# A change to a kernel

A Trainium2 kernel in Tile. Each change is traced through the code before it is run; then its result is given, and at the end why.

## The inputs

From the reference program:

~~~python
D_MODEL = 2048
BATCH = 1
SEQ = 256
DEPTH = 1
DA_HEADS = 8
DA_HEAD_DIM = 64
DA_V_DIM = 2 * DA_HEAD_DIM
NSA_HEADS = 16
NSA_KV_GROUPS = 4
NSA_HEADS_PER_GROUP = NSA_HEADS // NSA_KV_GROUPS
NSA_HEAD_DIM = 64
CMP_BLOCK = 32
CMP_STRIDE = 16
CMP_HIDDEN = 256
SLC_BLOCK = 64
SLC_TOPK = 16
N_LOCAL_BLOCKS = 2
WINDOW = 512
Q_BLOCK = 128
REL_BUCKETS = 32
REL_MAX_DIST = 128
REL_HEADS = DA_HEADS + NSA_HEADS
PEER_HEADS = 8
PEER_NKEYS = 128
PEER_EXPERTS = PEER_NKEYS * PEER_NKEYS
PEER_KEY_DIM = 128
PEER_TOPK = 16
PEER_CHUNK = 128
DN_ALPHA = (2 * DEPTH) ** 0.25
DN_BETA = (8 * DEPTH) ** -0.25
LN_EPS = 1e-5
NEG = -1e30
FORCE_SCORE = 1e4
DA_QK_W = DA_HEADS * 2 * DA_HEAD_DIM
DA_V_W = DA_HEADS * DA_V_DIM
NSA_Q_W = NSA_HEADS * NSA_HEAD_DIM
NSA_KV_W = NSA_KV_GROUPS * NSA_HEAD_DIM
NSA_GATE_W = 3 * NSA_HEADS
IN_SIZES = (DA_QK_W, DA_QK_W, DA_V_W, NSA_Q_W, NSA_KV_W, NSA_KV_W, NSA_KV_W, NSA_KV_W, NSA_KV_W, NSA_KV_W, NSA_GATE_W, D_MODEL, D_MODEL)
~~~

The reference program's inputs, by name, type and shape:

~~~text
x: float32 [1, 256, 2048]
w_in: float32 [1, 2048, 9776]
da_lam_q: float32 [1, 2, 64]
da_lam_k: float32 [1, 2, 64]
da_subln_g: float32 [1, 128]
cmp_pe_k: float32 [1, 32, 64]
cmp_w1_k: float32 [1, 2048, 256]
cmp_w2_k: float32 [1, 256, 64]
cmp_pe_v: float32 [1, 32, 64]
cmp_w1_v: float32 [1, 2048, 256]
cmp_w2_v: float32 [1, 256, 64]
w_branch_da: float32 [1, 1024, 2048]
w_branch_nsa: float32 [1, 1024, 2048]
w_out: float32 [1, 2048, 2048]
ln1_g: float32 [1, 2048]
ln1_b: float32 [1, 2048]
peer_wq: float32 [1, 2048, 1024]
peer_subkey1: float32 [1, 128, 64]
peer_subkey2: float32 [1, 128, 64]
peer_u: float32 [1, 16384, 2048]
peer_v: float32 [1, 16384, 2048]
ln2_g: float32 [1, 2048]
ln2_b: float32 [1, 2048]
rel_bias: float32 [32, 24]
~~~

## The kernel

This version passes the check below. Parts that the changes do not touch are left out, as marked.

~~~python
import math
from contextlib import ExitStack
import numpy as np
import concourse.bass as bass
import concourse.tile as tile
from concourse import mybir
from concourse._compat import with_exitstack
F32 = mybir.dt.float32
F32R = mybir.dt.float32r
F16 = mybir.dt.float16
BF16 = mybir.dt.bfloat16
U32 = mybir.dt.uint32
I32 = mybir.dt.int32
AF = mybir.ActivationFunctionType
OP = mybir.AluOpType
AX = mybir.AxisListType
PSUM = bass.MemoryType.PSUM
DRAM = bass.MemoryType.DRAM
S = 256
D = 2048
KT = 16
HALF = 1024
ALPHA = 2.0 ** 0.25
EPS = 1e-5
BIG = 3.0e38
NEG = -1e30
NCB = 15
NCAND = 50
I2 = 128
GSCALE = 2.0 ** 14
GCOST = 1.05
WARM = 12
CHUNKS = (
    ("qd0", "T", 512), ("qd1", "T", 512), ("kd0", "T", 512), ("kd1", "T", 512),
    ("vd0", "N", 512), ("vd1", "N", 512), ("cc", "T", 512), ("kk", "T", 512),
    ("qn0", "T", 512), ("qn1", "T", 512), ("vm0", "N", 280), ("vm1", "N", 280),
    ("g0", "T", 512), ("g1", "T", 512), ("g2", "T", 512), ("g3", "T", 512),
    ("g4", "T", 512), ("g5", "T", 512), ("g6", "T", 512), ("g7", "T", 512),
)
CAND_SEGS = ((0, 1, 16), (1, 1, 8), (2, 1, 5), (3, 1, 4), (4, 1, 3), (5, 3, 2), (8, 8, 1))
def dap(t, offset, ap):
    return bass.AP(tensor=t.tensor, offset=t.offset + offset, ap=ap)
class Stream:
    def __init__(self, nc, pool, nraw, nsplit):
        self.nc = nc
        self.pool = pool
        self.nraw = nraw
        self.nsplit = nsplit
        self.jobs = []
        self.raw = {}
# ... lines 51 to 55 left out
        self.depth = 2
        self.share = False
    def add(self, src, width, kind="split", dest=None, into=None):
        self.jobs.append((src, width, kind, dest, into))
    def load_to(self, n):
        while self.loaded < min(n, len(self.jobs)):
            src, width, _, _, t = self.jobs[self.loaded]
            if t is None:
                t = self.pool.tile([128, HALF], F32, name="raw", bufs=self.nraw)
            self.nc.sync.dma_start(t[:, :width], src)
            self.raw[self.loaded] = t
            self.loaded += 1
    def split_upto(self, n, sub=None):
        sub = sub or self.nc.vector
        while self.split_to < min(n, len(self.jobs), self.cap or n):
            i = self.split_to
            self.load_to(i + 1)
            _, width, kind, dest, _ = self.jobs[i]
            raw = self.raw.pop(i)
            if kind == "split":
                his, los = [], []
                nb = 1 if width <= 512 else 2
                w = width // nb
                for b in range(nb):
                    hi = self.pool.tile([128, 512], F32R, name="hi", bufs=self.nsplit)
                    lo = self.pool.tile([128, 512], F32R, name="lo", bufs=self.nsplit)
                    r = raw[:, b * w:b * w + w]
                    self.nc.scalar.copy(hi[:, :w], r)
                    (self.nc.gpsimd if self.share and b else sub).tensor_tensor(lo[:, :w], r, hi[:, :w].bitcast(F32), op=OP.subtract)
                    his.append(hi[:, :w])
                    los.append(lo[:, :w])
                self.parts[i] = (his, los)
            elif kind == "dest":
                hv, lv = dest()
                self.nc.scalar.copy(hv, raw[:, :width])
                sub.tensor_tensor(lv, raw[:, :width], hv.bitcast(F32), op=OP.subtract)
                self.parts[i] = None
            else:
                self.parts[i] = (raw,)
            self.split_to += 1
    def take(self):
        i = self.pos
        self.pos += 1
        self.split_upto(i + 1)
        return self.parts.pop(i)
    def ahead(self):
        self.split_upto(self.pos + self.depth)
        self.load_ahead()
    def load_ahead(self):
        n, free = self.split_to, self.nraw
        while n < len(self.jobs) and (free or self.jobs[n][4] is not None):
            free -= self.jobs[n][4] is None
            n += 1
        self.load_to(n)
@with_exitstack
def block_kernel(ctx, tc, x, xT, w_in, rel_bias, onehot, lamq, lamk, subln_g, pe, w1, w2k, w2v, cmask,
                 wbda, wbnsa, wout, ln1_gT, ln1_bT, ln1_g, ln1_b, wq, subk, u, v, ln2_g, ln2_b, out):
    nc = tc.nc
    V, A, PE, GP = nc.vector, nc.scalar, nc.tensor, nc.gpsimd
    ctx.enter_context(tc.manual_schedule())
    const = ctx.enter_context(tc.tile_pool(name="const", bufs=1))
    stream = ctx.enter_context(tc.tile_pool(name="stream", bufs=3))
    dram = ctx.enter_context(tc.tile_pool(name="dram", bufs=1, space=DRAM))
    psctx = ExitStack()
    ps = psctx.enter_context(tc.tile_pool(name="ps", bufs=1, space=PSUM))
    W = Stream(nc, stream, 3, 6)
# ... lines 122 to 124 left out
    state = {"c": 0.0}
    def flush(every=False):
        for q in (deferred, late) if every else (deferred,):
            for f in q:
                f()
            q.clear()
    def step(fn, credit=1.0):
        part = W.take()
        flush()
        now, late[:] = list(late), []
        state["c"] = min(state["c"] + credit, 2.0)
        post = None
        while credit and slots and state["c"] > 0 and post is None:
            cost, pre, post = slots.pop(0)
            state["c"] -= cost
            if pre:
                pre()
        for f in now:
            f()
        W.ahead()
        fn(*(part or ()))
        if post:
            post()
    def drain():
        flush(True)
        while slots:
            _, pre, post = slots.pop(0)
            if pre:
                pre()
            if post:
                post()
            flush()
    def bg(cost, pre, post=None):
        slots.append((cost, pre, post))
    def bank(name, bufs):
        return ps.tile([128, 512], F32, name=name, bufs=bufs)
    def mm(o, a, b, start, stop):
        PE.matmul(o, a, b, start=start, stop=stop, skip_group_check=True)
    def mm_T(bk, his, los, mh, ml, k0, klast):
        for a, (h, l) in enumerate(zip(his, los)):
            k = k0 + a
            for cb in range(4):
                o = bk[cb // 2][:, 256 * (cb % 2):256 * (cb % 2) + 256]
                cs = slice(128 * cb, 128 * cb + 128)
                mm(o, h[:, cs], mh[:, k, :], k == 0 and cb % 2 == 0, False)
                mm(o, h[:, cs], ml[:, k, :], False, False)
                mm(o, l[:, cs], mh[:, k, :], False, k == klast)
    def mm_N(bk, his, los, sh, sl, k0, tiles, kfirst=0, klast=15):
        for a, (h, l) in enumerate(zip(his, los)):
            k = k0 + a
            for t in tiles:
                ts = slice(128 * t, 128 * t + 128)
                mm(bk[t], sh[:, k, ts], h, k == kfirst, False)
                mm(bk[t], sh[:, k, ts], l, False, False)
                mm(bk[t], sl[:, k, ts], h, False, k == klast)
    def halves(pair):
        return [[t[:, 0:512], t[:, 512:1024]] for t in pair]
    def identity(pool):
        t = pool.tile([128, 128], F32, name="ident")
        GP.memset(t, 0.0)
        GP.affine_select(out=t, in_=t, compare_op=OP.not_equal, fill=1.0, base=0,
                         pattern=[[-1, 128]], channel_multiplier=1)
        return t
    eps = const.tile([128, 1], F32, name="eps")
    V.memset(eps, EPS)
    bias_d = dram.tile([24, 383], F32, name="bias_d")
    h_d = dram.tile([128, 2, D], F32, name="h_d")
    act_d = dram.tile([I2 // 2, 128, 512], F32, name="act_d")
    pL = ExitStack()
    lp = pL.enter_context(tc.tile_pool(name="lp", bufs=1))
    ident = identity(lp)
    warm = bank("tp", 1)
    for _ in range(WARM):
        mm(warm[:, 0:128], ident, ident, True, True)
    pX = ExitStack()
    xp = pX.enter_context(tc.tile_pool(name="xp", bufs=1))
    pA = ExitStack()
    xhi = xp.tile([128, KT, S], F32R, name="xhi")
    xlo = xp.tile([128, KT, S], F32R, name="xlo")
    def x_job(k, n):
        W.add(dap(xT, k * S, [[KT * S, 128], [1, n * S]]), n * S, "dest",
              lambda: [t[:, k:k + n, :].rearrange("p a b -> p (a b)") for t in (xhi, xlo)],
              xraw[:, k * S:(k + n) * S])
        plan.append(("x", None, 0, 0, n // 4))
    xraw = lp.tile([128, KT * S], F32, name="gn")
    plan = []
    off = 0
    for name, form, width in CHUNKS:
        for j in range(8):
# ... lines 214 to 219 left out
            else:
                if name == "qd0" and j % 2 == 0:
                    x_job(2 * j, 4)
                W.add(dap(w_in, off, [[2 * width, 128], [1, 2 * width]]), 2 * width)
# ... lines 224 to 233 left out
    for n in range(4):
        for j in range(8):
            W.add(dap(wout, (n * 8 + j) * 128 * 1024, [[1024, 128], [1, 1024]]), 1024,
                  *(("dest", lambda j=j: hold[j]) if n == 3 and j < 6 else ()))
    for n in range(2):
        for j in range(8):
            W.add(dap(wq, (n * 8 + j) * 128 * 1024, [[1024, 128], [1, 1024]]), 1024,
                  *(("dest", lambda: hold["q"]) if n == 0 and j == 3 else ()))
    for i2 in range(I2):
        for j in range(2):
            W.add(dap(u, (2 * i2 + j) * 128 * 1024, [[1024, 128], [1, 1024]]), 1024)
    W.load_ahead()
    ap_ = pA.enter_context(tc.tile_pool(name="attn", bufs=1))
    early = lp.tile([128, 4096], F32, name="gd")
    relb = ap_.tile([64, 24], F32, name="relb")
# ... lines 249 to 253 left out
    def bias_mm():
        bps = bank("lg", 2)
        PE.matmul(bps[0:24, 0:383], relb, oneh, start=True, stop=True)
        deferred.append(lambda: V.tensor_copy(brow, bps[0:24, 0:383]))
# ... lines 258 to 262 left out
    def bcast(dst, src, n):
        GP.dma_start(dst, dap(src, 0, [[0, 128], [1, n]]))
    lq = early[:, 768:896]
    lk = early[:, 896:1024]
    gsub = ap_.tile([128, 128], F32, name="gsub")
# ... lines 268 to 270 left out
    cm = ap_.tile([128, 2, 2, NCB], F32, name="cm")
    GP.dma_start(cm, cmask)
    pet = ap_.tile([128, 2, 16], F32, name="pet")
    GP.dma_start(pet, pe)
    w2ks = ap_.tile([128, 2, 128], F32, name="w2ks")
    w2vs = ap_.tile([128, 2, 64], F32, name="w2vs")
# ... lines 277 to 279 left out
    nlam = ap_.tile([128, 1], F32, name="nlam")
    lsum = ap_.tile([128, 2], F32, name="lsum")
    lam_init = 0.8 - 0.6 * math.exp(0.0)
    def lam():
        V.tensor_tensor(lq, lq, lk, op=OP.mult)
        V.tensor_reduce(out=lsum, in_=lq.rearrange("p (a b) -> p a b", a=2), op=OP.add, axis=AX.X)
        A.activation(lsum, lsum, AF.Exp)
        V.tensor_tensor(nlam, lsum[:, 1:2], lsum[:, 0:1], op=OP.subtract)
        V.tensor_scalar(nlam, nlam, -lam_init, None, op0=OP.add)
    bg(1, lam)
    qdT = ap_.tile([128, 8, S], F32, name="qdT")
    kdT = ap_.tile([128, 8, S], F32, name="kdT")
    qs = [ap_.tile([128, 8, S], F32R, name=f"qs{i}") for i in range(2)]
    vd = ap_.tile([128, 2, 1024], F32, name="vd")
    khi = ap_.tile([128, 4, 2, S], F32R, name="khi")
    klo = ap_.tile([128, 4, 2, S], F32R, name="klo")
    vm = ap_.tile([128, 2, 560], F32, name="vm")
    cT = early[:, 1024:2048].rearrange("p (a s) -> p a s", a=4)
    AT = [early[:, 2048 + 1024 * i:2048 + 1024 * i + 960].rearrange("p (a g c) -> p a g c", a=16, g=4)
# ... lines 299 to 301 left out
    hidK = ap_.tile([128, 2, 4, NCB], F32, name="hidK")
    hidV = ap_.tile([128, 2, 4, 4, 32], F32, name="hidV")
    kcT = ap_.tile([128, 4, 2, 16], F32, name="kcT")
    vcb = ap_.tile([128, 4, 256], F32, name="vcb")
    on = lp.tile([128, 2, D], F32, name="r1")
# ... lines 307 to 309 left out
    gsig = ap_.tile([128, 2, 48], F32, name="gsig")
# ... lines 311 to 313 left out
    def evac_T(name, acc, *bs):
        for b in bs:
            src = acc[b].rearrange("p (a s) -> p a s", a=2)
            if name in ("qd0", "qd1"):
                k = 4 * int(name[2]) + 2 * b
# ... lines 319 to 331 left out
            elif name[0] == "g":
                nm = "gd" if name[1] < "4" else "gn"
                if nm not in gt:
                    gt[nm] = lp.tile([128, KT, S], F32, name=nm)
# ... lines 336 to 345 left out
            else:
                A.copy(cT[:, 2 * b:2 * b + 2, :], src)
        if name == "cc" and 1 in bs:
            for i, (kv, g) in enumerate([(kv, g) for kv in range(2) for g in range(4)]):
                slots.insert(i, (0.6, lambda kv=kv, g=g: build_AT(kv, g), None))
            for kv in range(2):
                slots.insert(8 + kv, (1.0, lambda kv=kv: split_AT(kv), None))
    def evac_N(name, width, acc):
        for t in range(2):
            dst = vd if name[1] == "d" else vm
            k = int(name[2]) * width
            A.copy(dst[:, t, k:k + width], acc[t][:, :width])
        if name == "vm1":
            A.activation(gsig, vm[:, :, 512:560], AF.Exp, scale=-1.0)
            V.tensor_scalar(gsig, gsig, 1.0, None, op0=OP.add)
            V.reciprocal(gsig, gsig)
    vb = []
    def split_v():
        t = ap_.tile([128, 4, 2, 512], BF16, name="vd")
        vb.extend(t[:, i, :, :] for i in range(3))
        vs = vm[:, :, 0:512]
        for i in range(3):
            A.copy(vb[i], vs)
            if i < 2:
                GP.tensor_tensor(vs, vs, vb[i], op=OP.subtract)
        w = gsig.rearrange("p t (h b) -> p t h b", b=3)[:, :, :, 1:3]
        V.tensor_scalar(w, w, 1.0 / GSCALE, None, op0=OP.mult)
    def build_AT(kv, g):
        src = cT[64 * (g % 2):64 * (g % 2) + 64, 2 * kv + g // 2, :]
        for jj in range(2):
            s = bass.AP(tensor=src.tensor, offset=src.offset + jj, ap=[list(src.ap[0]), [2, 16], [16, NCB]])
            V.tensor_tensor(AT[kv][64 * jj:64 * jj + 64, :, g, :], s,
                            pet[64 * jj:64 * jj + 64, kv, :, None].to_broadcast([64, 16, NCB]), op=OP.add)
    def split_AT(kv):
        if kv == 0:
            t = lp.tile([128, 4096], F32R, name="gn")
            views = [t[:, 960 * i:960 * i + 960].rearrange("p (a g c) -> p a g c", a=16, g=4) for i in range(4)]
            AThi.extend(views[0:2])
            ATlo.extend(views[2:4])
        A.copy(AThi[kv], AT[kv])
        GP.tensor_tensor(ATlo[kv], AT[kv], AThi[kv].bitcast(F32), op=OP.subtract)
    tbs = {}
    def load_tb(h):
        if h < 24 and h not in tbs:
            t = ap_.tile([128, S], F32, name="tb", bufs=4)
            GP.dma_start(t, dap(bias_d, h * 383, [[1, 128], [1, S]]))
            tbs[h] = t
    units = [("da", h) for h in range(8)] + [(br, h) for h in range(16) for br in ("slc", "win")]
    ust = {}
    def u_logits(un):
        kind, h = un
        st = ust.setdefault(un, {})
        if kind == "da":
# ... lines 399 to 401 left out
            for m in range(2):
                lg = bank("lg", 2)
                q = qdT[64 * m:64 * m + 64, h, :]
                k = kdT[64 * m:64 * m + 64, h, :]
                mm(lg[:, 0:256], q[:, 128:256], k, True, True)
                mm(lg[:, 256:384], q[:, 0:128], k[:, 0:128], True, True)
                st["lg"].append((lg[:, 0:256], lg[:, 256:384]))
        elif kind == "slc":
# ... lines 410 to 414 left out
            for i, kt in enumerate((khi, klo)):
                mm(late_, q[:, 128:256], kt[:, g, :, :], i == 0, i == 1)
            for i, kt in enumerate((khi, klo)):
                mm(early_[:, 0:256], q[:, 0:128], kt[:, g, :, 0:128], i == 0, i == 1)
            for i, br in enumerate(("slc", "win")):
                ust.setdefault((br, h), {})["lg"] = [(late_[:, 256 * i:256 * i + 256],
                                                      early_[:, 128 * i:128 * i + 128])]
    def u_softmax(un):
# ... lines 423 to 427 left out
        nm = ap_.tile([128, 4], F32, name="nm", bufs=3)
        sm = ap_.tile([128, 4], F32, name="sm", bufs=6)
        st["P"] = []
        for m, lg in enumerate(st["lg"]):
            P = ap_.tile([128, 384], F32, name="P", bufs=4)
# ... lines 433 to 439 left out
        rs = ap_.tile([128, 4], F32, name="rs", bufs=6)
        V.reciprocal(rs[:, 0:2 * n], sm[:, 0:2 * n])
        if kind == "da":
            c = ap_.tile([128, 2], F32, name="cda", bufs=3)
# ... lines 444 to 457 left out
    def u_trans(un):
        st = ust[un]
        tp = bank("tp", 1)
        P = st["P"][0]
        for b in range(3):
            PE.transpose(tp[:, 128 * b:128 * b + 128], P[:, 128 * b:128 * b + 128], ident)
        st["tp"] = tp
    def u_evac(un):
        st = ust[un]
        wt = ap_.tile([128, 384], F32, name="wt", bufs=3)
# ... lines 468 to 478 left out
    def u_pv(un):
# ... lines 480 to 484 left out
        else:
            n, c0 = 64, (0 if kind == "slc" else 256) + (h // 4) * 64
            hi, lo = st["wt"]
            terms = [(hi, vb[0]), (hi, vb[1]), (hi, vb[2]), (lo, vb[0]), (lo, vb[1])]
        pv = st["pv"] = bank("pv", 1)
        cs = slice(c0, c0 + n)
        blocks = [(pv[:, n:2 * n], slice(128 * kb, 128 * kb + 128), kb, kb == 0, kb == 1) for kb in range(2)]
        for o, ws, kb, first, last in blocks + [(pv[:, 0:n], slice(256, 384), 0, True, True)]:
            for i, (w, vv) in enumerate(terms):
                mm(o, w[:, ws], vv[:, kb, cs], first and i == 0, last and i == len(terms) - 1)
    def u_out(un):
        kind, h = un
        st = ust.pop(un)
        rs, pv = st["rs"], st["pv"]
        for t in range(2):
            r = rs[:, 1 - t:2 - t]
            if kind == "da":
                V.tensor_scalar(o_sb[:, t, h * 128:h * 128 + 128], pv[:, t * 128:t * 128 + 128], r, None, op0=OP.mult)
            else:
                d = n_sb[:, t, h * 64:h * 64 + 64]
                V.scalar_tensor_tensor(d, pv[:, t * 64:t * 64 + 64], r, d, op0=OP.mult, op1=OP.add)
# ... lines 506 to 508 left out
            def pre(k=k):
                if 0 <= k - 1 < n:
                    u_softmax(us[k - 1])
                if 0 <= k - 3 < n:
                    u_evac(us[k - 3])
                if 0 <= k - 5 < n:
                    u_out(us[k - 5])
            def post(k=k):
                if 0 <= k < n:
                    u_logits(us[k])
                if 0 <= k - 2 < n:
                    u_trans(us[k - 2])
                if 0 <= k - 4 < n:
                    u_pv(us[k - 4])
# ... lines 523 to 527 left out
    def da_finish():
        st = {}
        def squares(t):
            if t == 0:
                st["sq"] = ap_.tile([128, 2, 1024], F32, name="vd")
                st["ss"] = ap_.tile([128, 2, 8], F32, name="ss")
            sq = st["sq"][:, t, :]
            V.tensor_tensor(sq, o_sb[:, t, :], o_sb[:, t, :], op=OP.mult)
            V.tensor_reduce(out=st["ss"][:, t, :], in_=sq.rearrange("p (h e) -> p h e", h=8), op=OP.add, axis=AX.X)
        def rms():
            ss = st["ss"]
            A.activation(ss, ss, AF.Sqrt, scale=1.0 / 128.0, bias=eps)
            V.reciprocal(ss, ss)
            V.tensor_scalar(ss, ss, 1.0 - lam_init, None, op0=OP.mult)
        def scale(t):
            ov = o_sb[:, t, :].rearrange("p (h e) -> p h e", h=8)
            V.tensor_tensor(ov, ov, st["ss"][:, t, :, None].to_broadcast([128, 8, 128]), op=OP.mult)
            V.tensor_tensor(ov, ov, gsub[:, None, :].to_broadcast([128, 8, 128]), op=OP.mult)
# ... lines 546 to 549 left out
        bg(2, lambda: scale(1))
    def to_T(src, hi, lo):
        def part(b):
            tp = bank("tp", 1)
            for a in range(2):
                for t in range(2):
                    PE.transpose(tp[:, 256 * a + 128 * t:256 * a + 128 * t + 128],
                                 src[:, t, (2 * b + a) * 128:(2 * b + a) * 128 + 128], ident)
            def ev():
                tv = tp.rearrange("p (a s) -> p a s", a=2)
                A.copy(hi[:, 2 * b:2 * b + 2, :], tv)
                V.tensor_tensor(lo[:, 2 * b:2 * b + 2, :], tv, hi[:, 2 * b:2 * b + 2, :].bitcast(F32),
                                op=OP.subtract)
            deferred.append(ev)
# ... lines 564 to 578 left out
    def w1_evac():
        hid = early[0:60, 1024:1536].rearrange("p (k n) -> p k n", k=2)
        for kv in range(2):
            A.copy(hid[:, kv, :], hps[kv][0:60, 0:256])
        slots.insert(0, (1, None, lambda: w1_trans(hid)))
    def w1_trans(hid):
# ... lines 585 to 589 left out
        def ev():
            A.activation(hidK, tp[:, 0:120].rearrange("p (b g c) -> p b g c", b=2, g=4), AF.Gelu_apprx_tanh)
            hv = ap_.tile([128, 2, 60], F32, name="hv")
            A.activation(hv, tp[:, 120:240].rearrange("p (b n) -> p b n", b=2), AF.Gelu_apprx_tanh)
            for b in range(2):
                V.tensor_copy(hidV[:, b, :, :, 0:NCB],
                              hv[:, b, :].rearrange("p (g c) -> p g c", g=4)[:, :, None, :]
                              .to_broadcast([128, 4, 4, NCB]))
# ... lines 598 to 605 left out
        def ev():
            for o in range(2):
                here = slice(64 * o, 64 * o + 64)
                V.tensor_copy(kcT[here, :, o, 0:NCB], p[here, 0:60].rearrange("p (g c) -> p g c", g=4))
            for r in range(4):
                V.tensor_copy(vcb[32 * r:32 * r + 32, :, 64 * r:64 * r + 64],
                              p[32 * r:32 * r + 32, 64:320].rearrange("p (g d) -> p g d", g=4))
        deferred.append(ev)
    cst = {}
    def cmp_logits():
        lg = bank("lg", 2)
        for t in range(2):
            for hp in range(8):
                mm(lg[:, t * 256 + hp * 32:t * 256 + hp * 32 + 32],
                   qnT[:, hp // 4, hp % 4, t * 128:t * 128 + 128], kcT[:, hp // 2, :, :], True, True)
        cst["lg"] = lg.rearrange("p (t h c) -> p t h c", t=2, h=16)
    def cmp_softmax():
        Pc = ap_.tile([128, 2, 16, 32], F32, name="hidV")
        GP.memset(Pc, 0.0)
        mx = ap_.tile([128, 2, 16], F32, name="cmx")
# ... lines 626 to 635 left out
    def cmp_weights():
        Pc, mx = cst["P"], cst["r"]
        for t in range(2):
            p1 = Pc[:, t, :, 0:NCB]
            V.tensor_tensor(p1, p1, cm[:, t, 1, None, :].to_broadcast([128, 16, NCB]), op=OP.mult)
            V.tensor_reduce(out=mx[:, t, :], in_=p1, op=OP.add, axis=AX.X)
        V.tensor_scalar(mx, mx, 1e-30, None, op0=OP.max)
        V.reciprocal(mx, mx)
        for t in range(2):
            V.tensor_tensor(mx[:, t, :], mx[:, t, :],
                            gsig[:, t, :].rearrange("p (h b) -> p h b", b=3)[:, :, 0], op=OP.mult)
    def cmp_trans(t):
        tp = bank("tp", 1)
        for b in range(4):
            PE.transpose(tp[:, 128 * b:128 * b + 128],
                         cst["P"][:, t, 4 * b:4 * b + 4, :].rearrange("p a b -> p (a b)"), ident)
        def ev():
            cw = ap_.tile([128, 512], F32, name="cw")
            A.copy(cw, tp)
            cst["w"] = cw
        deferred.append(ev)
    def cmp_pv(t, b):
        pv = bank("pv", 1)
        for a in range(2):
            g = 2 * b + a
            mm(pv[:, 256 * a:256 * a + 256], cst["w"][:, 128 * g:128 * g + 128], vcb[:, g, :], True, True)
        def ev():
            V.tensor_tensor(n_sb[:, t, 512 * b:512 * b + 512].rearrange("p (h d) -> p h d", h=8),
                            pv.rearrange("p (h d) -> p h d", h=8),
                            cst["r"][:, t, 8 * b:8 * b + 8, None].to_broadcast([128, 8, 64]), op=OP.mult)
        deferred.append(ev)
    parts = {}
    def parts_of(nm, tags):
        parts[nm] = [ap_.tile([128, 8, S], F32R, name=tag) for tag in tags]
    acc = {}
    for name, form, width, j, half in plan:
        if name == "x":
            step(lambda: None, half)
            continue
        if name == "w1":
            step(lambda hi, lo, kv=width, jj=j: w1_step(kv, jj, hi, lo), 0)
            continue
        if name == "cc" and j == 1:
            pipeline(units[:8], 2.6)
            da_finish()
            bg(1, lambda: parts_of("a", ("qdT", "kdT")))
            for b in range(4):
                bg(1, None, lambda b=b: to_T(o_sb, *parts["a"])(b))
        if name == "g0" and j == 0:
            bg(1, None, cmp_kv)
            bg(1, None, cmp_logits)
# ... lines 687 to 698 left out
        if form == "T":
            def fn(hi, lo, j=j, half=half):
                if j == 0 and half == 0:
                    acc["b"] = [bank("acc", 4) for _ in range(2)]
                mm_T(acc["b"], hi, lo, xhi, xlo, 2 * j + half, 15)
            step(fn, 0.5 if name == "qd0" and j == 0 else 1)
            if j == 7:
                def ev(name=name, b=acc["b"]):
                    evac_T(name, b, 0)
                    late.append(lambda: evac_T(name, b, 1))
                late.append(ev)
        else:
            def fn(hi, lo, j=j, width=width):
                if j == 0:
                    acc["b"] = [bank("acc", 4) for _ in range(2)]
                mm_N([b[:, :width] for b in acc["b"]], hi, lo, xhi, xlo, 2 * j, (0, 1))
            step(fn, width / 512)
            if j == 7:
                late.append(lambda name=name, width=width, b=acc["b"]: evac_N(name, width, b))
    mhi = xp.tile([128, KT, S], F32R, name="xhi")
    mlo = xp.tile([128, KT, S], F32R, name="xlo")
    def gates(nm, n, b):
        return gt[nm][:, 4 * n + 2 * b:4 * n + 2 * b + 2, :]
    def sigmoids(nm, n):
        g = gt[nm][:, 4 * n:4 * n + 4, :]
        A.activation(g, g, AF.Sigmoid)
    def merge_a(n, bk):
        sigmoids("gd", n)
        for b in range(2):
            gd = gates("gd", n, b)
            V.tensor_tensor(gd, bk[b].rearrange("p (a s) -> p a s", a=2), gd, op=OP.mult)
    def merge_b(n, bk, b):
        gd, gn = gates("gd", n, b), gates("gn", n, b)
        V.tensor_tensor(gn, bk[b].rearrange("p (a s) -> p a s", a=2), gn, op=OP.mult)
        V.tensor_tensor(gd, gd, gn, op=OP.add)
    def merge_parts(n, b):
        k = 4 * n + 2 * b
        gd = gates("gd", n, b)
        A.copy(mhi[:, k:k + 2, :], gd)
        V.tensor_tensor(mlo[:, k:k + 2, :], gd, mhi[:, k:k + 2, :].bitcast(F32), op=OP.subtract)
    def merge(n, bk):
        bg(1, lambda: [sigmoids("gn", n), merge_b(n, bk, 0)])
        bg(1, lambda: [merge_b(n, bk, 1), merge_parts(n, 0)])
        bg(1, lambda: merge_parts(n, 1))
    for n in range(4):
        for br in range(2):
            bk = [bank("acc", 4) for _ in range(2)]
            if n == 0 and br == 1:
                drain()
                W.share = False
            shi, slo = parts["a" if br == 0 else "n"]
            for j in range(4):
                def fn(hi, lo, j=j):
                    mm_T(bk, hi, lo, shi, slo, 2 * j, 7)
                step(fn)
            if br == 0:
# ... lines 755 to 759 left out
    r1 = lp.tile([128, 2, D], F32, name="r1")
    xt = lp.tile([128, 2, D], F32, name="gd")
# ... lines 762 to 765 left out
    st1 = const.tile([128, 2, 4, 6], F32, name="st")
    pH = ExitStack()
    hp = pH.enter_context(tc.tile_pool(name="hold", bufs=1))
    for j in range(2, 6):
        hold[j] = [hp.tile([128, HALF], F32R, name=f"h{x}{j}") for x in "hl"]
    hgn = lp.tile([128, 4, HALF], F32R, name="gn")
# ... lines 772 to 774 left out
    g1T = const.tile([128, KT], F32, name="g1T")
    b1T = const.tile([128, KT], F32, name="b1T")
    GP.dma_start(g1T, ln1_gT)
    GP.dma_start(b1T, ln1_bT)
    def residual(r, st, h, bk, t, n):
        d = r[:, t, n * 512:n * 512 + 512]
        V.scalar_tensor_tensor(d, h[:, t, n * 512:n * 512 + 512], ALPHA, bk, op0=OP.mult, op1=OP.add)
        V.bn_stats(out=st[:, t, n, :], in_=d)
    W.cap = W.pos + 33
    for n in range(4):
        bk = [bank("acc", 4) for _ in range(2)]
        def out_mm(j, hi, lo, ts_, bk=bk, **flags):
            mm_N(bk, hi, lo, mhi, mlo, 2 * j, ts_, **flags)
        for j in range(8):
            def fn(*parts, j=j):
                if n == 3:
                    hold[j] = parts or halves(hold[j])
                out_mm(j, *(parts or hold[j]), (0, 1) if n < 3 else (0,))
            W.depth = 2 if n < 2 or n == 2 and j < 5 else min(2 * j - 7, 5) if n == 2 else 5
            step(fn)
        if n < 3:
            deferred.append(lambda n=n, bk=bk: [residual(r1, st1, xt, bk[t], t, n) for t in range(2)])
    flush()
    def stats(st, t):
        mv = const.tile([128, 2], F32, name="mv", bufs=2)
        rstd = const.tile([128, 1], F32, name="rstd", bufs=2)
        V.bn_aggr(out=mv, in_=st[:, t, :, :].rearrange("p a b -> p (a b)"))
        A.activation(rstd, mv[:, 1:2], AF.Sqrt, bias=eps)
        V.reciprocal(rstd, rstd)
        return mv, rstd
    def norm(t):
        residual(r1, st1, xt, bk[t], t, 3)
        mv, rstd = stats(st1, t)
        for n in range(4):
            d = r1[:, t, n * 512:n * 512 + 512]
            V.tensor_scalar(d, d, mv[:, 0:1], rstd, op0=OP.subtract, op1=OP.mult)
    norm(0)
    pY = ExitStack()
    yp = pY.enter_context(tc.tile_pool(name="yp", bufs=1, side="right"))
    yhi = yp.tile([128, KT, S], F32R, name="yhi")
    ylo = yp.tile([128, KT, S], F32R, name="ylo")
    def y_trans(t):
        tps = []
        for c in range(4):
            tp = bank(*(("lg", 2) if c < 2 else ("tp", 1) if c == 2 else ("pv", 1)))
            for a in range(4):
                PE.transpose(tp[:, 128 * a:128 * a + 128], r1[:, t, (4 * c + a) * 128:(4 * c + a) * 128 + 128], ident)
            tps.append(tp)
        return tps
    def y_parts(t, tps, sub_eng):
        def sub(c, yt):
            h, l = [y[:, 4 * c:4 * c + 4, 128 * t:128 * t + 128] for y in (yhi, ylo)]
            sub_eng.tensor_tensor(l, yt, h.bitcast(F32), op=OP.subtract)
        last = None
        for c, tp in enumerate(tps):
            yt = hp.tile([128, 4, 128], F32, name="yt", bufs=2)
            for a in range(4):
# ... lines 832 to 835 left out
                else:
                    A.activation(yt[:, a, :], i, AF.Identity, scale=g1T[:, k:k + 1], bias=b1T[:, k:k + 1])
            A.copy(yhi[:, 4 * c:4 * c + 4, 128 * t:128 * t + 128], yt)
            if last:
                sub(*last)
            last = (c, yt)
        sub(*last)
    def out_1(js):
        for j in js:
            out_mm(j, *hold[j], (1,), kfirst=12, klast=11)
# ... lines 846 to 850 left out
    y_parts(0, tps, V)
    bkq = [bank("acc", 4) for _ in range(2)]
    first = [W.take() or halves(hold["q"]) for _ in range(4)]
    for j in range(4):
        mm_N(bkq, *first[j], yhi, ylo, 2 * j, (0,))
    norm(1)
    tps = y_trans(1)
    y_parts(1, tps, V)
    for j in range(4):
        mm_N(bkq, *first[j], yhi, ylo, 2 * j, (1,))
    W.ahead()
    pH.close()
    pX.close()
    pT = ExitStack()
    slotT = yp.tile([128, 4, S], F16, name="slotT")
    tk = pT.enter_context(tc.tile_pool(name="tk", bufs=1, side="right"))
    gb = lp.tile([128, 2, D], F32, name="gd")
    def rows_of(dst, src, q):
        c = slice(HALF * q, HALF * q + HALF)
        GP.dma_start(dst[:, c], dap(src, HALF * q, [[0, 128], [1, HALF]]))
# ... lines 871 to 875 left out
    iota = tk.tile([128, 64], F32, name="iota")
    GP.iota(iota, pattern=[[1, 64]], base=0, channel_multiplier=0, allow_small_or_imprecise_dtypes=True)
    sk = tk.tile([128, 256], F32, name="sk")
# ... lines 879 to 881 left out
    sc = tk.tile([128, 2, 8, 256], F32, name="sc")
    vv = tk.tile([128, 2, 8, 2, 16], F32, name="vv")
    ix = tk.tile([128, 2, 8, 2, 16], U32, name="ix")
    ixf = tk.tile([128, 2, 8, 2, 16], F32, name="ixf")
    cand = tk.tile([128, 2, 8, NCAND], F32, name="cand")
    cid = tk.tile([128, 2, 8, NCAND], F32, name="cid")
    best = tk.tile([128, 2, 8, 16], F32, name="best")
    pos = tk.tile([128, 2, 8, 16], U32, name="pos")
    posf = tk.tile([128, 2, 8, 16], F32, name="posf")
    eid = tk.tile([128, 2, 8, 16], F32, name="eid")
    eidi = tk.tile([128, 2, 8, 16], I32, name="eidi")
    sel = tk.tile([128, 3, 2, 128], F32, name="sel")
    gsum = tk.tile([128, 2, 8], F32, name="gsum")
    qrow = tk.tile([128, 2, 512], F32, name="qrow")
    qts = {}
    def h_rows():
        for t in range(2):
            for n in range(4):
                c = slice(n * 512, n * 512 + 512)
                d = r1[:, t, c]
                GP.tensor_tensor(d, d, gb[:, 0, c], op=OP.mult)
                GP.tensor_tensor(d, d, gb[:, 1, c], op=OP.add)
            GP.dma_start(h_d[:, t, :], r1[:, t, :])
    def q_rows():
        qts[0] = tk.tile([128, 4, S], F32, name="qt", bufs=2)
        for t in range(2):
            A.copy(qrow[:, t, :], bkq[t])
    def q_trans(t):
        tp = bank("tp", 1)
        for a in range(4):
            PE.transpose(tp[:, 128 * a:128 * a + 128], qrow[:, t, 128 * a:128 * a + 128], ident_k)
        deferred.append(lambda: A.copy(qts[0][:, :, 128 * t:128 * t + 128], tp.rearrange("p (a s) -> p a s", a=4)))
    def q_evac(bk):
        qts[1] = tk.tile([128, 4, S], F32, name="qt", bufs=2)
        for b in range(2):
            A.copy(qts[1][:, 2 * b:2 * b + 2, :], bk[b].rearrange("p (a s) -> p a s", a=2))
    def scores(h):
        lg = bank("lg", 2)
        for t in range(2):
            mm(lg[:, 256 * t:256 * t + 256], qts[h // 4][:, h % 4, 128 * t:128 * t + 128], sk, True, True)
        deferred.append(lambda: A.copy(sc[:, :, h, :], lg.rearrange("p (t n) -> p t n", t=2)))
    def top16(items):
        for src, o, i in items:
            V.max(out=o[:, 0:8], in_=src)
        ws = []
        for src, o, i in items:
            V.max_index(out=i[:, 0:8], in_max=o[:, 0:8], in_values=src)
            w = tk.tile([128, 128], F32, name="wk", bufs=4)[:, 0:src.shape[-1]]
            V.match_replace(out=w, in_to_replace=o[:, 0:8], in_values=src, imm_value=-BIG)
            ws.append(w)
        for (src, o, i), w in zip(items, ws):
            V.max(out=o[:, 8:16], in_=w)
        for (src, o, i), w in zip(items, ws):
            V.max_index(out=i[:, 8:16], in_max=o[:, 8:16], in_values=w)
    def key_top(h, t):
        top16([(sc[:, t, h, 128 * b:128 * b + 128], vv[:, t, h, b, :], ix[:, t, h, b, :]) for b in range(2)])
# ... lines 938 to 954 left out
    def cand_top(t, h):
        top16([(cand[:, t, k, :], best[:, t, k, :], pos[:, t, k, :]) for k in (h, h + 1)])
    eqs = {}
    def pick(t, h):
        if h == 0:
            V.tensor_copy(posf[:, t], pos[:, t])
        eq = tk.tile([128, 16, NCAND], F32, name="eq", bufs=2)
# ... lines 962 to 983 left out
    def sel_T(t):
        tp = bank("tp", 1)
        for c in range(3):
            PE.transpose(tp[:, 128 * c:128 * c + 128], sel[:, c, t, :], ident_k)
        def ev():
            ts = slice(128 * t, 128 * t + 128)
            A.copy(slotT[:, 0:2, ts], tp[:, 0:256].rearrange("p (c s) -> p c s", c=2))
            A.activation(slotT[:, 2, ts], tp[:, 256:384], AF.Copy, scale=GSCALE)
            V.scalar_tensor_tensor(slotT[:, 3, ts], tp[:, 256:384], GSCALE, slotT[:, 2, ts],
                                   op0=OP.mult, op1=OP.subtract)
        deferred.append(ev)
    gs = {"done": False}
    pG = [ExitStack() for _ in range(3)]
    ctx.enter_context(pG[0])
    HI = I2 // 2
    NP = I2 // 2
    def open_G(i):
        if i == 0:
            h_rows()
            pL.close()
        else:
            pT.close()
            gs["oh"] = pO.enter_context(tc.tile_pool(name="ohp", bufs=1, side="right"))
            gs["n0"] = len(stashed)
            keys = gs["keys"] = gs["oh"].tile([128, 128], F16, name="keys")
            GP.iota(keys, pattern=[[1, 128]], base=0, channel_multiplier=0, allow_small_or_imprecise_dtypes=True)
        gp = pG[i].enter_context(tc.tile_pool(name=f"gp{i}", bufs=1))
        gs["G", i] = gp.tile([128, HI, S], F32, name=f"G{i}")
    bg(0.5, lambda: open_G(0))
    for c in range(2):
        if c == 0:
            for j in range(4, 8):
                step(lambda hi, lo, j=j: mm_N(bkq, hi, lo, yhi, ylo, 2 * j, (0, 1)))
            deferred.append(q_rows)
            for t in range(2):
                bg(0.5, None, lambda t=t: q_trans(t))
        else:
            bk = [bank("acc", 4) for _ in range(2)]
            for j in range(8):
                step(lambda hi, lo, j=j: mm_T(bk, hi, lo, yhi, ylo, 2 * j, 15))
            deferred.append(lambda bk=bk: q_evac(bk))
        for h in range(4 * c, 4 * c + 4):
# ... lines 1026 to 1037 left out
    def G_pair(p):
        q = p % (NP // 2)
        return gs["G", p // (NP // 2)][:, 2 * q:2 * q + 2, :].rearrange("p a s -> p (a s)")
    def g_onehot(q):
        oa = gs["oh"].tile([128, 4, 128], F16, name="oa", bufs=2)
        eq = gs["oh"].tile([128, 4, 128], F16, name="eq", bufs=1)
        ob = gs["oh"].tile([128, 2, 4, 128], F16, name="ob", bufs=2)
        key1, key2, ghi, glo = [slotT[:, c, 4 * q:4 * q + 4, None].to_broadcast([128, 4, 128]) for c in range(4)]
        keys = gs["keys"][:, None, :].to_broadcast([128, 4, 128])
        V.tensor_tensor(eq, keys, key2, op=OP.is_equal)
        GP.tensor_tensor(ob[:, 0], eq, ghi, op=OP.mult)
        GP.tensor_tensor(ob[:, 1], eq, glo, op=OP.mult)
        V.tensor_tensor(oa, keys, key1, op=OP.is_equal)
        gs[q] = (oa, ob)
    def g_mm(q):
        gps = bank("lg", 2)
        oa, ob = gs.pop(q)
        for k in range(4):
            for c in range(2):
                mm(gps[:, 128 * k:128 * k + 128], oa[:, k, :], ob[:, c, k, :], k == 0 and c == 0, c == 1)
        def ev():
            gv = gps.rearrange("p (t i) -> p i t", t=4)
            ts = slice(4 * q, 4 * q + 4)
            n0 = min(2 * gs["n0"], HI)
            g0, g1 = gs["G", 0], gs["G", 1]
            V.scalar_tensor_tensor(g0[:, 0:n0, ts], gv[:, 0:n0, :], 1.0 / GSCALE, g0[:, 0:n0, ts],
                                   op0=OP.mult, op1=OP.mult)
            if n0 < HI:
                A.activation(g0[:, n0:HI, ts], gv[:, n0:HI, :], AF.Copy, scale=1.0 / GSCALE)
            A.activation(g1[:, :, ts], gv[:, HI:I2, :], AF.Copy, scale=1.0 / GSCALE)
            if q == 63:
                gs["done"] = True
                pO.close()
# ... lines 1071 to 1073 left out
        bg(GCOST, lambda q=q: g_onehot(q) if q < 64 else None, lambda q=q: g_mm(q - 1) if q else None)
    stashed, spilled = [], []
    for p in range(NP):
        bk = bank("acc", 4)
        for b in range(2):
            for j in range(2):
                def fn(hi, lo, b=b, j=j):
                    o = bk[:, 256 * b:256 * b + 256]
                    for a in range(8):
                        k = 8 * j + a
                        h, l = [x[a // 4][:, 128 * (a % 4):128 * (a % 4) + 128] for x in (hi, lo)]
                        mm(o, h, yhi[:, k, :], k == 0 and b == 0, False)
                        mm(o, h, ylo[:, k, :], False, False)
                        mm(o, l, yhi[:, k, :], False, k == 15)
                step(fn)
        def ev(p=p, bk=bk):
            if ("G", 1) not in gs and p < NP // 2:
                A.activation(G_pair(p), bk, AF.Gelu_apprx_tanh)
                stashed.append(p)
                return
            act = yp.tile([128, 512], F32, name="act", bufs=1)
            A.activation(act, bk, AF.Gelu_apprx_tanh)
            if gs["done"]:
                V.tensor_tensor(G_pair(p), act, G_pair(p), op=OP.mult)
            else:
                A.dma_start(act_d[p], act)
                spilled.append(p)
# ... lines 1101 to 1111 left out
    w0 = pG[2].enter_context(tc.tile_pool(name="w0", bufs=1))
    back = {}
    wsp = {}
    def reload(n):
        if n < NP and vorder[n] in spilled:
            t = wp.tile([128, 512], F32, name="back", bufs=3)
            GP.dma_start(t, act_d[vorder[n]])
            back[n] = t
    def wsplit(n):
        if n >= NP:
            return
        g = G_pair(vorder[n])
        if n in back:
            V.tensor_tensor(g, back.pop(n), g, op=OP.mult)
        pool, bufs = (wp, 3) if n else (w0, 1)
        whi = pool.tile([128, 512], F32R, name="whi", bufs=bufs)
        wlo = pool.tile([128, 512], F32R, name="wlo", bufs=bufs)
        A.copy(whi, g)
        V.tensor_tensor(wlo, g, whi.bitcast(F32), op=OP.subtract)
        wsp[n] = (whi, wlo)
    wsplit(0)
    W.split_upto(W.pos + 2)
    flush()
    psctx.close()
    pY.close()
    vps = ctx.enter_context(tc.tile_pool(name="vps", bufs=1, space=PSUM, reuse_waits="tile"))
    wp = ctx.enter_context(tc.tile_pool(name="wp", bufs=1, side="right"))
    acc = [[vps.tile([128, 512], F32, name=f"o{t}{c}") for c in range(4)] for t in range(2)]
    second_half = [n for n in range(NP) if vorder[n] >= NP // 2]
    st2 = const.tile([128, 2, 4, 6], F32, name="st")
    fin = {}
    def open_tail():
        pG[1].close()
        fp = ctx.enter_context(tc.tile_pool(name="fp", bufs=1))
        fin["h"] = fp.tile([128, 2, D], F32, name="hb")
        fin["g"] = fp.tile([128, 2, D], F32, name="g2")
# ... lines 1148 to 1152 left out
            for q in range(2):
                pieces.append(lambda i=i, src=src, q=q: rows_of(fin["g"][:, i, :], src, q))
        for n, b in held[:3]:
            for j in range(2):
                last_hold[n, b, j] = [fp.tile([128, HALF], F32R, name=f"v{x}{n}{b}{j}") for x in "hl"]
    pieces = []
    def v_mm(n, b, j, hi, lo, ts_, cs=(0, 1)):
        whi, wlo = wsp[n]
        first = n == 0 and b == 0
        last = n == NP - 1 and b == 1
        for t in ts_:
            ws = slice(256 * b + 128 * t, 256 * b + 128 * t + 128)
            for w, m, f, l in ((whi, hi, first, False), (whi, lo, False, False), (wlo, hi, False, last)):
                for c in cs:
                    mm(acc[t][2 * j + c], w[:, ws], m[c], f, l)
    for n in range(3):
        reload(n)
    for n in range(NP):
        if n == max(second_half) + 1:
            open_tail()
        reload(n + 3)
        if n < NP - 2:
            bg(0, lambda n=n: wsplit(n + 1))
        for b in range(2):
            for j in range(2):
                if n == NP - 3 and (b, j) == (0, 1):
                    bg(0, lambda: wsplit(NP - 1))
                if pieces and j == 1:
                    pieces.pop(0)()
                def fn(*parts):
                    if (n, b) in held:
                        parts = last_hold[n, b, j] = parts or halves(last_hold[n, b, j])
                    v_mm(n, b, j, *parts, (0,) if (n, b) in held else (0, 1))
# ... lines 1186 to 1189 left out
        if n == NP - 12:
            A.activation(const.tile([128, 1], F32, name="rstd", bufs=2), eps, AF.Sqrt)
# ... lines 1192 to 1195 left out
    def chunk(t, n):
        return h2[:, t, n * 512:n * 512 + 512], slice(n * 512, n * 512 + 512)
    def store(t, n):
        d, c = chunk(t, n)
        nc.sync.dma_start(out[t, :, c], d)
    def by_pool(t, n, mv, rstd):
        if n == 0:
            nmr = fin["n", t] = const.tile([128, 1], F32, name="nmr", bufs=2)
            V.scalar_tensor_tensor(nmr, mv[:, 0:1], -1.0, rstd, op0=OP.mult, op1=OP.mult)
        d, c = chunk(t, n)
        A.activation(d, d, AF.Identity, scale=rstd, bias=fin["n", t])
        GP.tensor_tensor(d, d, g2[:, 0, c], op=OP.mult)
        GP.tensor_tensor(d, d, g2[:, 1, c], op=OP.add)
        store(t, n)
    def by_dve(t, n, mv, rstd):
        d, c = chunk(t, n)
        V.scalar_tensor_tensor(d, d, mv[:, 0:1], g2[:, 0, c], op0=OP.subtract, op1=OP.mult)
        V.scalar_tensor_tensor(d, d, rstd, g2[:, 1, c], op0=OP.mult, op1=OP.add)
        store(t, n)
    for n in range(4):
        residual(h2, st2, h2, acc[0][n], 0, n)
    s0 = stats(st2, 0)
    for n in range(3):
        by_pool(0, n, *s0)
    for n in range(2):
        residual(h2, st2, h2, acc[1][n], 1, n)
    by_dve(0, 3, *s0)
    for n in range(2, 4):
        residual(h2, st2, h2, acc[1][n], 1, n)
    s1 = stats(st2, 1)
    by_pool(1, 0, *s1)
    for n in range(1, 4):
        by_dve(1, n, *s1)
_SHAPE = (1, 256, 2048)
def _tiles(w, width):
    w = np.asarray(w)
    K, N = w.shape
    return w.reshape(K // 256, 2, 128, N // width, width).transpose(3, 0, 2, 1, 4).reshape(-1)
def _buckets():
    n = np.maximum(255 - np.arange(383), 0)
    nf = np.maximum(n, 1).astype(np.float32)
    large = 16 + (np.log(nf / np.float32(16)) / np.float32(math.log(8)) * np.float32(16)).astype(np.int32)
    b = np.where(n < 16, n, np.minimum(large, 31))
    e = np.zeros((64, 383), np.float32)
    valid = 255 - np.arange(383) >= 0
    e[b[valid], np.arange(383)[valid]] = 1.0
    e[32, ~valid] = 1.0
    return e
def _cmask():
    q = np.arange(256).reshape(2, 128)
    ok = (np.arange(NCB)[None, None, :] * 16 + 31) <= q[:, :, None]
    m = np.stack([np.where(ok, 0.0, NEG), ok.astype(np.float64)], axis=2)
    return np.ascontiguousarray(m.transpose(1, 0, 2, 3)).astype(np.float32)
def _layout(i):
    i = {k: np.asarray(a) for k, a in i.items()}
    w = i["w_in"][0]
    o = np.cumsum([0, 1024, 1024, 1024, 1024, 256, 256, 256, 256, 256, 256, 48, 2048, 2048])
    c = [w[:, o[k]:o[k + 1]] for k in range(13)]
    qd, kd, vd, qn, kc, vc, ks, vs, kw, vw, gbr, gda, gnsa = c
    cat = lambda *a: np.concatenate(a, axis=1)
    w_in = np.concatenate([
        _tiles(cat(qd, kd, vd, kc, vc, ks, kw, qn), 512),
        _tiles(cat(vs, vw, gbr), 280),
        _tiles(cat(gda, gnsa), 512)])
    x = i["x"][0]
    w1 = np.stack([i["cmp_w1_k"][0], i["cmp_w1_v"][0]])
    pe = np.stack([i["cmp_pe_k"][0], i["cmp_pe_v"][0]])
    return {
        "x": x.reshape(2, 128, D),
        "xT": x.T.reshape(KT, 128, S).transpose(1, 0, 2),
        "w_in": w_in,
        "rel_bias": i["rel_bias"],
        "onehot": _buckets()[:, ::-1],
        "lamq": i["da_lam_q"].reshape(128),
        "lamk": i["da_lam_k"].reshape(128),
        "subln_g": i["da_subln_g"].reshape(128),
        "pe": pe.reshape(2, 16, 2, 64).transpose(2, 3, 0, 1).reshape(128, 2, 16),
        "w1": w1.reshape(2, 4, 4, 128, 256).transpose(0, 1, 3, 2, 4).reshape(-1),
        "w2k": i["cmp_w2_k"][0].reshape(2, 128, 64).transpose(1, 0, 2),
        "w2v": i["cmp_w2_v"][0].reshape(2, 128, 64).transpose(1, 0, 2),
        "cmask": _cmask(),
        "wbda": _tiles(i["w_branch_da"][0], 512),
        "wbnsa": _tiles(i["w_branch_nsa"][0], 512),
        "wout": _tiles(i["w_out"][0], 512),
        "ln1_gT": i["ln1_g"].reshape(KT, 128).T,
        "ln1_bT": i["ln1_b"].reshape(KT, 128).T,
        "ln1_g": i["ln1_g"].reshape(D),
        "ln1_b": i["ln1_b"].reshape(D),
        "wq": _tiles(i["peer_wq"][0], 512),
        "subk": np.stack([i["peer_subkey1"][0].T, i["peer_subkey2"][0].T]),
        "u": i["peer_u"][0].reshape(128, 128, 2, 8, 128).transpose(1, 2, 4, 3, 0).reshape(-1),
        "v": i["peer_v"][0].reshape(128, 128, 2, HALF).transpose(1, 2, 0, 3).reshape(-1),
        "ln2_g": i["ln2_g"].reshape(D),
        "ln2_b": i["ln2_b"].reshape(D),
    }
_ARGS = ["x", "xT", "w_in", "rel_bias", "onehot", "lamq", "lamk", "subln_g", "pe", "w1", "w2k", "w2v", "cmask",
         "wbda", "wbnsa", "wout", "ln1_gT", "ln1_bT", "ln1_g", "ln1_b", "wq", "subk", "u", "v", "ln2_g", "ln2_b"]
def kernel(**inputs):
    import concourse.bacc as bacc
    from concourse.bass_utils import run_bass_kernel_spmd
    nc = bacc.Bacc("TRN2", target_bir_lowering=False, num_devices=1)
    laid = _layout(inputs)
    arrays, args = {}, []
    for name in _ARGS:
        a = np.ascontiguousarray(laid[name])
        arrays[f"in_{name}_dram"] = a
        args.append(nc.dram_tensor(f"in_{name}_dram", a.shape, mybir.dt.from_np(a.dtype), kind="ExternalInput").ap())
    args.append(nc.dram_tensor("out_0_dram", (2, 128, D), F32, kind="ExternalOutput").ap())
    with tile.TileContext(nc) as tc:
        block_kernel(tc, *args)
    r = run_bass_kernel_spmd(nc, [arrays], core_ids=[0])
    return np.asarray(r.results[0]["out_0_dram"]).reshape(_SHAPE)
~~~

## The check

Each version is built for the chip and then run in the instruction-level simulator with its race detector on. The run must end, and the outputs must be finite and agree with the reference within bounds. A version can fail by a data race, a semaphore race, a deadlock, NaN or inf, wrong values, a read of memory that it has not written, or a refusal by the build. The simulator fills memory that was never written with NaN and refuses most reads of bytes that still belong to an earlier tile. Tile gives a tile its slot at its first write; tiles of one tag take their slots in the order in which the code first writes them, while other ready work may be reordered; a deadlock over slots is found when the kernel is built. The race detector takes semaphore waits and drains, with what follows from them, as order. Queue order serves between TensorE's matmuls and transposes, except in the row-tile case below; on another engine it does not order a compute instruction's write after an earlier compute instruction's read, whatever the distance. It also counts as data races, when nothing orders them, two engines on one PSUM bank and 32-partition quadrant, reads included; two matmuls from different row tiles of one tiling mode into one bank and quadrant; and two Pool instructions in which different Q7 cores both read or both write the same 16 partitions, the cores being counted from each operand's start partition. A wait on an engine's compute instruction covers its earlier compute instructions. Most reads of SBUF or PSUM bytes last written under another tensor's name are refused, padding included.

## Change 1, to the kernel above

~~~diff
--- before.py
+++ after.py
@@ -30,6 +30,8 @@
 GSCALE = 2.0 ** 14
 GCOST = 1.05
 WARM = 12
+STAG = 8
+NSTAG = 8
 CHUNKS = (
     ("qd0", "T", 512), ("qd1", "T", 512), ("kd0", "T", 512), ("kd1", "T", 512),
     ("vd0", "N", 512), ("vd1", "N", 512), ("cc", "T", 512), ("kk", "T", 512),
@@ -77,8 +79,9 @@
                 nb = 1 if width <= 512 else 2
                 w = width // nb
                 for b in range(nb):
-                    hi = self.pool.tile([128, 512], F32R, name="hi", bufs=self.nsplit)
-                    lo = self.pool.tile([128, 512], F32R, name="lo", bufs=self.nsplit)
+                    o = STAG * (5 * i % NSTAG)
+                    hi, lo = [self.pool.tile([128, 512 + STAG * NSTAG], F32R, name=x, bufs=self.nsplit)[:, o:o + 512]
+                              for x in ("hi", "lo")]
                     r = raw[:, b * w:b * w + w]
                     self.nc.scalar.copy(hi[:, :w], r)
                     (self.nc.gpsimd if self.share and b else sub).tensor_tensor(lo[:, :w], r, hi[:, :w].bitcast(F32), op=OP.subtract)
@@ -1083,8 +1086,8 @@
                         k = 8 * j + a
                         h, l = [x[a // 4][:, 128 * (a % 4):128 * (a % 4) + 128] for x in (hi, lo)]
                         mm(o, h, yhi[:, k, :], k == 0 and b == 0, False)
-                        mm(o, h, ylo[:, k, :], False, False)
-                        mm(o, l, yhi[:, k, :], False, k == 15)
+                        for w, y in ((l, yhi), (h, ylo)) if p // 8 % 2 else ((h, ylo), (l, yhi)):
+                            mm(o, w, y[:, k, :], False, k == 15 and (w is l) == (p // 8 % 2 == 0))
                 step(fn)
         def ev(p=p, bk=bk):
             if ("G", 1) not in gs and p < NP // 2:
@@ -1124,8 +1127,8 @@
         if n in back:
             V.tensor_tensor(g, back.pop(n), g, op=OP.mult)
         pool, bufs = (wp, 3) if n else (w0, 1)
-        whi = pool.tile([128, 512], F32R, name="whi", bufs=bufs)
-        wlo = pool.tile([128, 512], F32R, name="wlo", bufs=bufs)
+        o = STAG * (3 * n % NSTAG)
+        whi, wlo = [pool.tile([128, 512 + STAG * NSTAG], F32R, name=x, bufs=bufs)[:, o:o + 512] for x in ("whi", "wlo")]
         A.copy(whi, g)
         V.tensor_tensor(wlo, g, whi.bitcast(F32), op=OP.subtract)
         wsp[n] = (whi, wlo)
@@ -1162,9 +1165,10 @@
         last = n == NP - 1 and b == 1
         for t in ts_:
             ws = slice(256 * b + 128 * t, 256 * b + 128 * t + 128)
-            for w, m, f, l in ((whi, hi, first, False), (whi, lo, False, False), (wlo, hi, False, last)):
-                for c in cs:
-                    mm(acc[t][2 * j + c], w[:, ws], m[c], f, l)
+            passes = ((whi, hi, first, False), (whi, lo, False, False), (wlo, hi, False, last))
+            order = [(k, c) for c in cs for k in passes] if n // 8 % 2 else [(k, c) for k in passes for c in cs]
+            for (w, m, f, l), c in order:
+                mm(acc[t][2 * j + c], w[:, ws], m[c], f, l)
     for n in range(3):
         reload(n)
     for n in range(NP):
~~~

### Trace

1. The diff by hunk.
 - Constants: `STAG = 8` and `NSTAG = 8` are added.
 - `split_upto`: the `hi` and `lo` tiles (pool `stream`, six slots each) grow from 512 to 576 fp32 columns. The code uses the window `[:, o:o + 512]`, with `o = 8 * (5 * i % 8)`.
 - U phase: the second and third products of each k swap order when `p // 8` is odd, and the stop flag is recomputed. The bank is `acc`.
 - `wsplit`: `whi` and `wlo` grow to 576 columns (pool `wp`, three slots; pool `w0`, one slot), with `o = 8 * (3 * n % 8)`.
 - `v_mm`: the nesting of passes and `cs` swaps when `n // 8` is odd. The banks are `acc[t][2*j + c]`.

2. Does any window leave its tile? For i = 0, 1, 2, 3 the value 5i mod 8 is 0, 5, 2, 7, so o is 0, 40, 16, 56. The greatest end is 56 + 512 = 568, which is within 576. For `wsplit`, 3n mod 8 also ends at 7 at most, so the end is again 568. Each start in bytes is a multiple of 32, which meets element alignment. Closed.

3. Are all read bytes written first? `self.nc.scalar.copy(hi[:, :w], r)` writes columns 0..w of the window, and the subtract writes the same columns of `lo`. Consumers receive `his.append(hi[:, :w])`, which is the same view. In `v_mm`, `w[:, ws]` reaches at most 256 + 128 + 128 = 512 columns of the window, all written by `A.copy(whi, g)` and the subtract into `wlo`. The 64 spare columns are never read. A previous tenant of the slot used another window, but the slot is handed over as a whole tile with its release. The trace finds no stale read here.

4. Are the views legal operands? `wk` in `top16` already slices the result of `tile()` in the same manner and passes it to VectorE. `hi[:, :w].bitcast(F32)` bitcasts a sliced view, as `hi[:, 2 * b:2 * b + 2, :].bitcast(F32)` does elsewhere. Partitions stay in dim 0 with a full 128 rows, and the partition step is one row of 576 elements. The dtype written by the ScalarE copy is still F32R. Closed by the unchanged dim 0.

5. U-phase flags. For p = 0, `p // 8 % 2` is 0, so the order is (h, ylo), (l, yhi). The stop flag is `k == 15 and (w is l) == True`, which falls on the last product. For p = 8 the order is (l, yhi), (h, ylo). The stop flag needs `(w is l) == False`, so w is h, again the last product. Objects h and l are distinct views, so `is` distinguishes them. The start stays on `mm(o, h, yhi[:, k, :], k == 0 and b == 0, False)`. For b = 1 the other half of the bank finds its bits clear and overwrites, because the one start cleared the whole 2 KiB bank, as the Trainium skill's PSUM page describes for groups on disjoint columns. The swap changes only the order of an fp32 sum. Closed.

6. `v_mm` flags. At n = 0 the old nesting applies (n // 8 = 0). Each bank's first matmul is (whi, hi, first) for each c, with t and j choosing further banks. At n = 8 the order is all passes for c = 0, then for c = 1, with both flags false. At n = 63, 63 // 8 = 7 is odd. The pass (wlo, hi, last) is still the third for its bank, and with b = 1 it closes that bank. The comprehension `[(k, c) for c in cs for k in passes]` unpacks correctly as `(w, m, f, l), c`. No bank meets another engine because of it. Closed.

7. Space growth. Each 64-column addition is 256 bytes per partition. `stream` gains 2 × 6 × 256 = 3072. `w0` gains 512 and `wp` gains 2 × 3 × 256 = 1536. The stream pool lives for the whole kernel, so every phase carries the 3072. The Trainium skill's SBUF page gives 224 KiB active less a 16 KiB DMA descriptor scratch: 229376 − 16384 = 212992 bytes, about 208 KiB usable.

8. Which phase is tightest? During the U phase, `open_G(1)` opens `ohp` and then allocates G1 while G0 is live. The `ev` of `g_mm` writes both `gs["G", 0]` and `gs["G", 1]`, and `g_onehot` uses `ohp` throughout, so both coexist with `yhi` and `ylo`. `pL`, `pH`, `pX` and `pT` are closed by then. Bytes per partition:
 - G0 and G1: 2 × 64 × 256 × 4 = 131072.
 - `yhi` and `ylo`: 2 × 16384 = 32768.
 - `slotT`: 4 × 256 × 2 = 2048.
 - `act`: 2048.
 - `ohp`: `keys` 256, `oa` 2 × 1024, `eq` 1024, `ob` 2 × 2048, in all 7424.
 - `const`: `eps` 32, `st` 192, `g1T` and `b1T` 128, `mv` 64, `rstd` 64, in all 480 so far. `nmr` adds 64 at the tail, giving 544 if its tag is reserved from the start.
 - `stream` before: `raw` 3 × 4096 = 12288, `hi` 12288, `lo` 12288, in all 36864.
 
 The total before is 131072 + 32768 + 2048 + 2048 + 7424 + 544 + 36864 = 212768. That is just below the limit of about 208 KiB, so the passing code fits, as it must. After the change `stream` is 39936, and the total is 215840, which is about 3,000 bytes over.

9. Could some of these not coexist? `act` is allocated from `yp` once G1 exists, or once `p >= NP // 2`. The test `if ("G", 1) not in gs and p < NP // 2` fails as soon as G1 is opened, so `act` is written while `pO` is open: its close comes only at `q == 63`, and the spill branch `A.dma_start(act_d[p], act)` exists for exactly that window. Dropping both `const` and `act` from the sum still gives 215840 − 544 − 2048 = 213248, above 212992. The large terms alone therefore exceed the limit. Left-out lines of `__init__` and 1071 to 1111 can add tiles but do not shrink these printed ones. The constructor argument 6 is printed in `W = Stream(nc, stream, 3, 6)`, and the tile line passes `bufs=self.nsplit`.

10. Other phases, briefly. When `w0` opens after `pO` has closed, the sum is 131072 + 32768 + 4096 + 39936 + 544 + 4608 = 213024, also slightly over if everything counted is reserved. At the V tail, G1 is gone. With `fp` at 32768 + 49152, `wp` at 6144 + 13824, G0 at 65536, `stream` and `const`, the sum is 207904, under the limit by about 4,900. The attention phase is not summed here.

11. Weighing. The windows, flags, sums and operand views all close. The one fault is the allocation in the U phase, where a kernel with very little to spare receives 3072 more in a pool that never closes. It does not depend on the schedule and is met while the kernel is being built, before any simulation. The remaining doubt is the exact usable size, which the Trainium skill gives as about 208 KiB. The forecast is that the build refuses the kernel for lack of SBUF space.

Verdict before the run: the build refuses it (chance of passing: 10 in 100).

### Result

The version was refused by the build.

~~~text
ValueError: Not enough space for pool "attn" with 89.96875 kb per partition, max_allocated=0 in MemoryType.SB. There was 87.8125 kb per partition left
  Pool allocated at kernel.py:249
  line 1309, in kernel: block_kernel(tc, *args)
~~~

## Trying a fix

Step 7 found the growth and step 8 expected it to fail in the U phase, but the build stops earlier, at `attn`. That pool needs 89.96875 kb and 87.8125 kb is left, so 2208 bytes are missing. The widened `hi` and `lo` lines in `split_upto` added 12 × 256 = 3072 bytes to `stream`; without them 864 bytes would have remained. Step 8's U-phase excess of about 3,000 bytes would show next. A repair has to return at least that much in the U phase, and 2208 bytes at `attn`. `raw` belongs to the same lasting pool, and one slot fewer returns 4096 bytes. The `hi` and `lo` slots cannot be cut instead: the three split jobs in `first` hold all six until the matmuls behind `y_parts(1, tps, V)`.

~~~diff
--- before.py
+++ after.py
@@ -122,5 +122,5 @@
     psctx = ExitStack()
     ps = psctx.enter_context(tc.tile_pool(name="ps", bufs=1, space=PSUM))
-    W = Stream(nc, stream, 3, 6)
+    W = Stream(nc, stream, 2, 6)
     deferred = []
     late = []
~~~

`stream` becomes 35840 bytes, 1024 below the passing version, so `attn` fits and step 8's sum falls to 211744. Step 10's sums fall to 208928 and 203808. `load_ahead` takes its count from `nraw`, so at most two pool-held raw tiles await their split, and all printed consumers take split parts. The risk is a left-out job that keeps `raw` in `parts` or loads further ahead, which could deadlock; that seems unlikely. Chance of passing: 88 in 100.

The patched version passed the check.

The run confirms that `attn` and every later pool fit with two `raw` slots, and that no left-out line needs a third; it was not run on a chip. The patch cures the fault by returning real space, 4096 bytes against 3072 of growth, and keeps every window and order of the change. It gives up one prefetched load. Trimming the tiles to 568 columns, where the windows end, returns only 384 bytes.

## Why change 1 failed

A pool is granted only if its whole size fits beside the pools that are still open, and the build tests this as each pool is placed. `stream` opens before `attn` and stays open to the end, so its slots count there as much as in the U phase. Before the change the 864 spare bytes protected `attn`. The growth in `wp` and `w0` comes later and has no part in this refusal.

On a chip. The build refuses this version, so no program exists and nothing reaches a chip.

The trace in hindsight. Step 7 decided it. Step 11's "The one fault is the allocation in the U phase" is false: `attn` is refused first. Step 10 left the attention phase unformed.

The U-phase sums of step 8 recount correctly, but that second overflow was never reached. The printed tiles of `stream`, `lp`, `xp` and `const` sum to 39936 + 49664 + 32768 + 544 = 122912. With the 89920 bytes left that is 212832, within 160 of 212992, which supports the limit that step 11 doubted.

In the patched version the U phase sums to 211744, which is about 1,100 under that limit.

To carry over. When tiles grow in a pool, multiply the growth by the slots and charge it to that pool and to every pool that opens while it is still open, in build order, because the first pool that no longer fits is the one refused.
